# A change to a kernel

A Trainium2 kernel in Tile for eight cores. Each change is traced through the code before it is run; then its result is given, and at the end why.

## The inputs

From the reference program:

~~~python
D_MODEL = 1024
BATCH = 1
SEQ = 512
DEPTH = 2
GRID_W = 64
CTX_LEN = 256
N_MIXERS = 4
NORM_EPS = 1e-6
ROPE_THETA = 10000.0
HEAD_DIM = 64
BLOCK = 128
NEG_INF = -1e30
DIFF_HEADS = D_MODEL // (2 * HEAD_DIM)
DIFF_V_DIM = 2 * HEAD_DIM
DIFF_QK_WIDTH = 2 * DIFF_HEADS * HEAD_DIM
DIFF_V_WIDTH = DIFF_HEADS * DIFF_V_DIM
SHORT_CONV_W = 3
WIN_Q_HEADS = D_MODEL // HEAD_DIM
WIN_KV_HEADS = 4
WIN_GROUP = WIN_Q_HEADS // WIN_KV_HEADS
WINDOW = 128
SPAN = BLOCK + 2 * WINDOW
CONF_CONV_W = 31
D_FF = -(-(8 * D_MODEL) // (3 * 256)) * 256
kernel_name = "hybrid_interleaved_diffusion_block"
_drawn_inputs = setup_float32
def setup_float32(seed: int = 0) -> dict:
    key = jax.random.key(0)
    keys = iter(jax.random.split(key, 48))
    def nrm(shape, std):
        return jax.random.normal(next(keys), shape, jnp.float32) * std
    def gain(shape):
        return 1.0 + nrm(shape, 0.05)
    d = D_MODEL
    n_a, n_b, n_c, n_d = (_n_layers_of(k) for k in range(N_MIXERS))
    return {
        "x": nrm((BATCH, SEQ, d), 1.0),
        "c": nrm((BATCH, d), 1.0),
        "ctx": nrm((BATCH, CTX_LEN, d), 1.0),
        "c_ctx": nrm((d,), 1.0),
        "ada_w": nrm((DEPTH, d, 6 * d), 0.5 * d ** -0.5),
        "ada_b": nrm((DEPTH, 6 * d), 0.02),
        "norm1": gain((DEPTH, d)),
        "norm2": gain((DEPTH, d)),
        "ffn_w_gate_up": nrm((DEPTH, d, 2 * D_FF), d ** -0.5),
        "ffn_w_down": nrm((DEPTH, D_FF, d), D_FF ** -0.5),
        "diff_w_qkv": nrm((n_a, d, 2 * DIFF_QK_WIDTH + DIFF_V_WIDTH), d ** -0.5),
        "diff_w_o": nrm((n_a, DIFF_V_WIDTH, d), DIFF_V_WIDTH ** -0.5),
        "diff_q_norm": gain((n_a, HEAD_DIM)),
        "diff_k_norm": gain((n_a, HEAD_DIM)),
        "diff_lam_q1": nrm((n_a, HEAD_DIM), 0.1),
        "diff_lam_k1": nrm((n_a, HEAD_DIM), 0.1),
        "diff_lam_q2": nrm((n_a, HEAD_DIM), 0.1),
        "diff_lam_k2": nrm((n_a, HEAD_DIM), 0.1),
        "diff_subln": gain((n_a, DIFF_V_DIM)),
        "sc_w_in": nrm((n_b, d, 3 * d), d ** -0.5),
        "sc_conv_w": nrm((n_b, SHORT_CONV_W, d), SHORT_CONV_W ** -0.5),
        "sc_w_out": nrm((n_b, d, d), d ** -0.5),
        "win_w_qkv": nrm((n_c, d, (WIN_Q_HEADS + 2 * WIN_KV_HEADS) * HEAD_DIM), d ** -0.5),
        "win_w_o": nrm((n_c, d, d), d ** -0.5),
        "win_q_norm": gain((n_c, HEAD_DIM)),
        "win_k_norm": gain((n_c, HEAD_DIM)),
        "win_sink": nrm((n_c, WIN_Q_HEADS), 0.5),
        "cf_w_pw1": nrm((n_d, d, 2 * d), d ** -0.5),
        "cf_b_pw1": nrm((n_d, 2 * d), 0.01),
        "cf_dw_w": nrm((n_d, CONF_CONV_W, d), CONF_CONV_W ** -0.5),
        "cf_dw_b": nrm((n_d, d), 0.01),
        "cf_ln_g": gain((n_d, d)),
        "cf_ln_b": nrm((n_d, d), 0.01),
        "cf_w_pw2": nrm((n_d, d, d), d ** -0.5),
        "cf_b_pw2": nrm((n_d, d), 0.01),
    }
def setup_float32(seed=0):
    import zlib
    import numpy as np
    out = dict(_drawn_inputs(seed))
    spreads = {}
    factors = {'diff_q_norm': 8.0,
     'diff_k_norm': 8.0,
     'diff_lam_q1': 200.0,
     'diff_lam_k1': 3.383,
     'diff_lam_q2': 3.51,
     'diff_subln': 4.124,
     'norm2': 3.703}
    for name, (base, spread) in spreads.items():
        noise = np.random.default_rng([zlib.crc32(name.encode()), seed]).standard_normal(out[name].shape)
        drawn = base * np.exp(spread * noise) if base else spread * noise
        out[name] = jnp.asarray(drawn.astype(out[name].dtype))
    for name, factor in factors.items():
        out[name] = (out[name] * factor).astype(out[name].dtype)
    return out
def setup_inputs():
    return {k: jnp.asarray(v).astype(jnp.bfloat16) for k, v in setup_float32(0).items()}
~~~

## The kernel

This version passes the check below. Parts that the changes do not touch are left out, as marked.

~~~python
from contextlib import ExitStack
import math
import numpy as np
import ml_dtypes
import concourse.bass as bass
from concourse import mybir
BF = mybir.dt.bfloat16
F32 = mybir.dt.float32
HF = mybir.dt.float16
ACT = mybir.ActivationFunctionType
ALU = mybir.AluOpType
AX = mybir.AxisListType
ENG = mybir.EngineType
NOSYNC = mybir.DependencyInfo(mybir.DependencyClass.NoSync, mybir.DependencyReason.DATA)
SYNC = mybir.DependencyInfo(mybir.DependencyClass.Sync, mybir.DependencyReason.DATA)
P = 128
NC = 8
GROUPS = [list(range(NC))]
EPS = 1e-6
LAM_INIT = 0.2
TAB_LE = "natural_log_exp_and_others"
TAB_SILU = "silu_and_others"
def input_shard_spec():
    return {"ffn_w_down": (None, ("core_a", "core_b", "hbm"), None)}
def _const_tables():
    m = np.zeros((P, 4, P), np.float32)
    m[:, 0] = np.eye(P)
    for i in range(P):
        if ((i % 64) // 16) % 2 == 0:
            m[i + 16, 1, i] = -1.0
        else:
            m[i - 16, 1, i] = 1.0
    m[:64, 2, :64] = 1.0
    m[64:, 2, 64:] = 1.0
    m[:, 3] = 1.0
    inv = 10000.0 ** (-np.arange(16, dtype=np.float64) / 16)
    ang = np.zeros((P, 64))
    for p in range(P):
        ang[p] = np.arange(64) * inv[p % 16]
    cs = np.stack([np.cos(ang), np.sin(ang)], axis=1).astype(np.float32)
    return m.astype(ml_dtypes.bfloat16), cs
def kernel(tc, ins, outs):
    with tc.manual_schedule(engines={ENG.PE}):
        _body(tc, ins, outs)
def _body(tc, ins, outs):
    nc = tc.nc
    out = outs[0]
    cm_np, ct_np = _const_tables()
    cm_d = nc.inline_tensor(cm_np, name="constmats")
    ct_d = nc.inline_tensor(ct_np, name="ropetab")
    es = ExitStack()
    sb = es.enter_context(tc.sbuf_pool(name="sb", bufs=1))
    pg = es.enter_context(tc.psum_pool(name="pg", bufs=2))
    sp_cm = tc.sbuf_pool(name="sp", bufs=1)
    pools = [sp_cm.__enter__()]
    def T(shape, dt, name):
        return pools[0].tile(shape, dt, name=name, tag=name)
    def K(shape, dt, name):
        return sb.tile(shape, dt, name=name)
    def after(inst, prev, kind=NOSYNC):
        tc.add_manual_dep(inst.ins, prev.ins.name, kind, reason="order")
    gates = {}
    def gate(name, inst):
        for l in gates.get(name, ()):
            after(l, inst, SYNC)
    queue = []
    def ld(dst, src, win=None, lim=3):
        l = nc.sync.dma_start(out=dst, in_=src)
        if queue:
            after(l, queue[-1])
        if len(queue) >= lim:
            after(l, queue[-lim], SYNC)
        queue.append(l)
        if win:
            gates.setdefault(win, []).append(l)
        return l
# ... lines 77 to 117 stand in the diff
    for h in range(8):
        a_src = ins["ada_w"][bass.ds(pid // 4, 1), h * 128:(h + 1) * 128, bass.ds((pid % 4) * 1536, 1536)]
        ld(ada1[:, h:h + 1, :], a_src.rearrange("o k c -> (o k) c"))
    wo = K([P, 8, 1024], BF, "wo")
    for h in range(8):
        ld(wo[:, h:h + 1, :], kp(ins["diff_w_o"][0][h * P:(h + 1) * P, :]))
    wgu, wd = [], []
    def load_ffn(l, win=None):
        g = K([P, 8, 704], BF, f"wgu{l}")
        for j in range(4):
            for q in range(2):
                ld(g[:, 2 * j:2 * j + 2, q * 352:(q + 1) * 352],
                   kp(ins["ffn_w_gate_up"][l][256 * j:256 * j + 256, bass.ds(pid * 352 + q * 2816, 352)]), win)
        d = K([P, 3, 1024], BF, f"wd{l}")
        for j in range(3):
            w = 96 if j == 2 else 128
            ld(d[0:w, j, :], ins["ffn_w_down"][l][j * P:j * P + w, :], win)
        wgu.append(g)
        wd.append(d)
    load_ffn(0, "O")
    win = K([P, 8, 384], BF, "win")
    for j in range(3):
        for q in range(2):
            ld(win[:, 4 * q:4 * q + 4, j * 128:(j + 1) * 128], kp(ins["sc_w_in"][0][512 * q:512 * q + 512, bass.ds(pid * 128 + j * 1024, 128)]), "A")
    wout = K([P, 8, 1024], BF, "wout")
    for h in range(8):
        ld(wout[:, h:h + 1, :], kp(ins["sc_w_out"][0][h * P:(h + 1) * P, :]), "A")
    load_ffn(1, "B")
    ident, perm, bones, ones = (cm[:, j, :] for j in range(4))
    epst = K([P, 2], F32, "epst")
    nc.vector.memset(epst[:, 0:1], EPS)
    nc.vector.memset(epst[:, 1:2], -math.log(8.0))
    zz = K([P, 512], BF, "zz")
    nc.vector.memset(zz[:], 0.0)
    def warm(n, w=512):
        pw = pg.tile([P, 512], F32, name="pw", tag="bk")
        for _ in range(n):
            nc.tensor.matmul(pw[:, 0:w], lhsT=zz[:, 0:P], rhs=zz[:, 0:w], start=True, stop=True)
    def gather(dst, src, pat="R p f -> S p R f"):
        with tc.collective(replica_groups=GROUPS, shared_outs=[dst], sems=1) as cc:
            (s,) = cc.sems
            inc = cc.remote_dma_broadcast_einops(dst, src, remote_sem=s, repeat=pat)
            cc.wait_inc(s, inc, acquire=[dst])
            return cc.last_trigger
    def alltoall(dst, src):
        with tc.collective(replica_groups=GROUPS, shared_outs=[dst], sems=1) as cc:
            (s,) = cc.sems
            inc = cc.remote_dma_broadcast_einops(dst, src, remote_sem=s, rearrange="R p S f -> S p R f")
            cc.wait_inc(s, inc, acquire=[dst])
            return cc.last_trigger
# ... lines 168 to 182 stand in the diff
                                 start=(k == 0), stop=(k == 7))
# ... lines 184 to 336 stand in the diff
                st[i] = dict(sm=T([P, 8], F32, f"sm{i}"), dd=T([P, 2, P], BF, f"dd{i}"), e=[])
            sm = st[i]["sm"]
            S = pb.tile([P, 1024], F32, name="S", tag="S")
            for lo, hi in ((0, 512), (512, 768)):
                nc.tensor.matmul(S[:, lo:hi], lhsT=qT[64 * m:64 * m + 64, i * P:(i + 1) * P], rhs=kT[64 * m:64 * m + 64, lo:hi],
                                 start=True, stop=True)
            nc.vector.tensor_reduce(out=sm[:, m:m + 1], in_=S[:, 0:768], axis=AX.X, op=ALU.max, negate=True)
# ... lines 344 to 354 stand in the diff
                for m in range(2):
                    nc.tensor.matmul(pt[:, kt * P:(kt + 1) * P], lhsT=st[i]["e"][m][:, kt * P:(kt + 1) * P], rhs=st[i]["dd"][:, m, :],
                                     start=(m == 0), stop=(m == 1))
            at = T([P, 6, P], BF, f"at{i}")
            st[i]["at"] = at
            atf = at[:].rearrange("p k q -> p (k q)")
# ... lines 361 to 371 stand in the diff
            nc.tensor.matmul(pos[:, 0:256], lhsT=ones, rhs=osq[:, c], start=True, stop=True)
# ... lines 373 to 407 stand in the diff
        onorm(1)
        nc.vector.tensor_tensor(out=mod[:].rearrange("p a b c -> p (a b c)"), in0=mB[:].rearrange("p r j -> p (r j)"), in1=abT, op=ALU.add)
        for l in range(2):
            nc.vector.scalar_tensor_tensor(out=S2[:, l, :], in0=mod[:, l, 4, :], scalar=1.0, in1=n2T[:, 8 * l:8 * l + 8], op0=ALU.add, op1=ALU.mult)
        nc.vector.scalar_tensor_tensor(out=S1b[:], in0=mod[:, 1, 1, :], scalar=1.0, in1=n1T[:, 8:16], op0=ALU.add, op1=ALU.mult)
    sp_cm.__exit__(None, None, None)
    pools[0] = es.enter_context(tc.sbuf_pool(name="sl", bufs=1, reuse_waits="tile"))
    oall = K([P, 8, 64], BF, "oall")
    trig = alltoall(oall[:], oTn[:].rearrange("p (s t) -> p s t", s=8))
    gate("O", trig)
    pf = es.enter_context(tc.psum_pool(name="pf", bufs=6, reuse_waits="tile"))
    def fb(name, dt=F32, shape=None):
        return pf.tile(shape or [P, 512], dt, name=name, tag="bk")
    last_exp = [None]
    tables = []
    class Norm:
        def __init__(self, h, nm):
            self.h, self.nm, self.n = h, nm, 0
            self.sq = T([P, 8, 64], BF, "nsq")
            self.pss = pg.tile([P, 512], F32, name="nss", tag="bk")
        def square(self, f):
            nc.scalar.activation(self.sq[:, f:f + 2, :], self.h[:, f:f + 2, :], ACT.Square)
        def add(self, f):
            for k in (f, f + 1):
                nc.tensor.matmul(self.pss[:, 0:64], lhsT=ones, rhs=self.sq[:, k, :], start=(self.n == 0), stop=(self.n == 7))
                self.n += 1
        def send(self, S, sh):
            h = self.h
            r = T([P, 64], F32, "nr")
            ln = nc.scalar.activation(r[:], self.pss[:, 0:64], ACT.Ln, bias=epst[:, 0:1], scale=1.0 / 1024)
            if tables:
                after(ln, tables[-1])
            last_exp[0] = nc.scalar.activation(r[:], r[:], ACT.Exp, scale=-0.5)
            pieces = [(0, 2), (2, 4), (4, 8)]
            dst = [T([P, 8, hi - lo, 64], BF, f"nag{lo}") for lo, hi in pieces]
            ta = [T([P, hi - lo, 64], F32, f"nt{lo}") for lo, hi in pieces]
            aa = [T([P, hi - lo, 64], BF, f"na{lo}") for lo, hi in pieces]
            with tc.collective(replica_groups=GROUPS, shared_outs=[t[:] for t in dst], sems=len(pieces)) as cc:
                incs = []
                for q, (lo, hi) in enumerate(pieces):
                    nc.vector.tensor_tensor(out=ta[q][:], in0=h[:, lo:hi, :], in1=r[:].unsqueeze(1).broadcast_to([P, hi - lo, 64]), op=ALU.mult)
                    for f in range(lo, hi):
                        if q < 2 or f % 2:
                            nc.vector.tensor_scalar(out=aa[q][:, f - lo, :], in0=ta[q][:, f - lo, :], scalar1=S[:, f:f + 1],
                                                    scalar2=sh[:, f:f + 1], op0=ALU.mult, op1=ALU.add)
                        else:
                            last_exp[0] = nc.scalar.activation(aa[q][:, f - lo, :], ta[q][:, f - lo, :], ACT.Identity,
                                                               bias=sh[:, f:f + 1], scale=S[:, f:f + 1])
                    incs.append(cc.remote_dma_broadcast_einops(dst[q][:].rearrange("p r f t -> p r (f t)"),
                                                               aa[q][:].rearrange("p f t -> p (f t)"), remote_sem=cc.sems[q],
                                                               repeat="R p f -> S p R f"))
                self.trigger = cc.last_trigger
                for q in range(len(pieces)):
                    cc.wait_inc(cc.sems[q], incs[q], acquire=[dst[q][:].rearrange("p r f t -> p r (f t)")])
            return [(lo, hi, dst[q]) for q, (lo, hi) in enumerate(pieces)]
    def out_proj(w, act_in, hin, gate_, nm):
        hn = K([P, 8, 64], F32, "h" + nm)
        nrm = Norm(hn, nm)
        for f in range(0, 8, 2):
            py = fb("py" + nm, shape=[P, 2, 64])
            for q in range(2):
                for k in range(8):
                    nc.tensor.matmul(py[:, q, :], lhsT=w[:, k, (f + q) * P:(f + q + 1) * P], rhs=act_in[:, k, :], start=(k == 0), stop=(k == 7))
            for q in range(2):
                nc.vector.scalar_tensor_tensor(out=hn[:, f + q, :], in0=py[:, q, :], scalar=gate_[:, f + q:f + q + 1],
                                               in1=hin[:, f + q, :], op0=ALU.mult, op1=ALU.add)
            nrm.square(f)
            if f:
                nrm.add(f - 2)
        nrm.add(6)
        return hn, nrm
    COLS = [(0, 128), (128, 256), (256, 352)]
    def ffn(l, ag, finish):
        pgs = [fb(f"pgu{j}") for j in range(6)]
        act = []
        with tc.issue_after(last_exp[0].ins):
            pl = nc.scalar.preload_act_table_set(TAB_SILU)
        for lo, hi, t in ag:
            for j in (0, 3, 1, 4, 2, 5):
                c0, c1 = COLS[j % 3]
                o = 352 * (j // 3)
                for k in range(lo, hi):
                    nc.tensor.matmul(pgs[j][0:c1 - c0, :], lhsT=wgu[l][:, k, o + c0:o + c1], rhs=t[:, :, k - lo, :],
                                     start=(k == 0), stop=(k == 7))
        for j in range(3):
# ... lines 493 to 495 left out
            after(si, pl)
            a = T([P, 512], BF, f"act{j}")
            nc.vector.tensor_tensor(out=a[0:w], in0=sg[0:w], in1=pgs[3 + j][0:w], op=ALU.mult)
            act.append((a, w))
        g2 = mod[:, l, 5, :]
        if l == 0:
            with tc.issue_after(si.ins):
                tables.append(nc.scalar.preload_act_table_set(TAB_LE))
        pieces = [(0, 2), (2, 4), (4, 6), (6, 8)]
        snd = [T([P, 8, hi - lo, 64], BF, f"snd{lo}") for lo, hi in pieces]
        rcv = [T([P, 8, hi - lo, 64], BF, f"rcv{lo}") for lo, hi in pieces]
        def mm(pd, ft, j):
            a, w = act[j]
            nc.tensor.matmul(pd[:], lhsT=wd[l][0:w, j, ft * P:(ft + 1) * P], rhs=a[0:w], start=(j == 0), stop=(j == 2))
        def evac(pd, ft):
            q = ft // 2
            dst = snd[q][:, :, ft % 2, :]
            src = pd[:].rearrange("p (s t) -> p s t", s=8)
            if ft == 7:
                nc.scalar.activation(dst[:, 0:4, :], src[:, 0:4, :], ACT.Copy, scale=g2[:, ft:ft + 1])
                nc.vector.tensor_scalar(out=dst[:, 4:8, :], in0=src[:, 4:8, :], scalar1=g2[:, ft:ft + 1], scalar2=None, op0=ALU.mult)
            elif ft % 2 == 1:
                nc.scalar.activation(dst, src, ACT.Copy, scale=g2[:, ft:ft + 1])
            else:
                nc.vector.tensor_scalar(out=dst, in0=src, scalar1=g2[:, ft:ft + 1], scalar2=None, op0=ALU.mult)
        def summed(q):
            lo, hi = pieces[q]
            pr = fb("prs", shape=[P, hi - lo, 64])
            for r in range(8):
                nc.tensor.matmul(pr[:], lhsT=ident, rhs=rcv[q][:, r, :, :], start=(r == 0), stop=(r == 7))
            return pr
        with tc.collective(replica_groups=GROUPS, shared_outs=[t[:] for t in rcv], sems=len(pieces)) as cc:
            incs = []
            pds = [pg.tile([P, 512], F32, name="pd", tag="bk") for _ in range(2)]
            for ft in range(2):
                mm(pds[ft], ft, 0)
                mm(pds[ft], ft, 1)
            for ft in range(8):
                if ft < 2:
                    mm(pds[ft], ft, 2)
                    pd = pds[ft]
                else:
                    pd = fb("pd")
                    for j in range(3):
                        mm(pd, ft, j)
                evac(pd, ft)
                if ft % 2:
                    q = ft // 2
                    incs.append(cc.remote_dma_broadcast_einops(rcv[q][:].rearrange("p r f t -> p r (f t)"),
                                                               snd[q][:].rearrange("p s f t -> p s (f t)"), remote_sem=cc.sems[q],
                                                               rearrange="R p S f -> S p R f"))
# ... lines 547 to 550 left out
    h1, nrm = out_proj(wo, oall, h0, mod[:, 0, 2, :], "1")
    ag = nrm.send(S2[:, 0, :], mod[:, 0, 3, :])
    gate("A", nrm.trigger)
    warm(12)
    h2 = K([P, 8, 64], F32, "h2")
    nrm2 = []
    def fin0(q, piece, pr):
        lo, hi = piece
        if q == 0:
            nrm2.append(Norm(h2, "2"))
        nc.vector.tensor_tensor(out=h2[:, lo:hi, :], in0=pr[:], in1=h1[:, lo:hi, :], op=ALU.add)
        nrm2[0].square(lo)
        if q:
            nrm2[0].add(lo - 2)
        if q == 3:
            nrm2[0].add(lo)
    ffn(0, ag, fin0)
    ag = nrm2[0].send(S1b[:], mod[:, 1, 0, :])
    gate("B", nrm2[0].trigger)
    warm(10)
    pcv = [fb(f"pcv{j}") for j in range(3)]
    for lo, hi, t in ag:
        for j in (1, 2, 0):
            for k in range(lo, hi):
                nc.tensor.matmul(pcv[j][:], lhsT=win[:, k, j * P:(j + 1) * P], rhs=t[:, :, k - lo, :], start=(k == 0), stop=(k == 7))
    csb = T([P, 512], F32, "csb")
    nc.scalar.copy(csb[:], pcv[1][:])
# ... lines 578 to 580 left out
    nc.vector.tensor_tensor(out=cu[:, 1:513], in0=pcv[2][:], in1=csb[:], op=ALU.mult)
    bsb = T([P, 512], F32, "bsb")
    nc.scalar.copy(bsb[:], pcv[0][:])
    gg = T([P, 512], BF, "gg")
    for hf in range(2):
# ... lines 586 to 588 left out
        nc.vector.tensor_tensor(out=gg[:, 256 * hf:256 * hf + 256], in0=pcc[:, 0:256], in1=bsb[:, 256 * hf:256 * hf + 256], op=ALU.mult)
    gall = K([P, 8, 64], BF, "gall")
    alltoall(gall[:], gg[:].rearrange("p (s t) -> p s t", s=8))
    warm(5)
    h3, nrm = out_proj(wout, gall, h2, mod[:, 1, 2, :], "4")
    ag = nrm.send(S2[:, 1, :], mod[:, 1, 3, :])
    warm(12)
    hb = K([P, 8, 64], BF, "hb")
    oas = []
    def fin1(q, piece, pr):
        lo, hi = piece
        nc.vector.tensor_tensor(out=hb[:, lo:hi, :], in0=pr[:], in1=h3[:, lo:hi, :], op=ALU.add)
        pot = fb("pot", BF, [P, 1024])
        for k in range(lo, hi):
            nc.tensor.transpose(pot[0:64, (k - lo) * P:(k - lo + 1) * P], hb[:, k, :], ident)
# ... lines 604 to 606 left out
        oas.append((ob, oa))
    ffn(1, ag, fin1)
    with tc.collective(replica_groups=GROUPS, shared_outs=[oa[:] for _, oa in oas], sems=4) as cc:
        incs = []
        for q, (ob, oa) in enumerate(oas):
            incs.append(cc.remote_dma_broadcast_einops(oa[:], ob[:], remote_sem=cc.sems[q], repeat="R p f -> S p R f"))
        for q, (ob, oa) in enumerate(oas):
            cc.wait_inc(cc.sems[q], incs[q], acquire=[oa[:]])
    for q, (ob, oa) in enumerate(oas):
        nc.sync.dma_start(out=out[0, :, q * 256:(q + 1) * 256].rearrange("(r t) c -> t r c", r=8), in_=oa[:])
    es.close()
~~~

## The check

Each version is built for the chip and then run in the instruction-level simulator with its race detector on. The run must end, and the outputs must be finite and agree with the reference within bounds. A version can fail by a data race, a semaphore race, a deadlock, NaN or inf, wrong values, a read of memory that it has not written, or a refusal by the build. The simulator fills memory that was never written with NaN and refuses most reads of bytes that still belong to an earlier tile. Tile gives a tile its slot at its first write; tiles of one tag take their slots in the order in which the code first writes them, while other ready work may be reordered; a deadlock over slots is found when the kernel is built.

## Change 1, to the kernel above

~~~diff
--- before.py
+++ after.py
@@ -77,41 +77,39 @@
     def kp(src):
         return src.rearrange("(k p) c -> p k c", p=P)
     nc.scalar.preload_act_table_set(TAB_LE)
-    cc2 = T([P, 2, 8], BF, "cc2")
-    with nc.allow_non_contiguous_dma("conditioning vectors, features on partitions"):
-        nc.scalar.dma_start(out=cc2[:, 0, :], in_=ins["c"][0].rearrange("(k p) -> p k", p=P))
-        nc.scalar.dma_start(out=cc2[:, 1, :], in_=ins["c_ctx"][:].rearrange("(k p) -> p k", p=P))
     xa = T([P, 6, 1024], BF, "xa")
     cm = K([P, 4, P], BF, "cm")
     ada0 = T([P, 8, 256], BF, "ada0")
-    va = T([112, P], BF, "va")
+    va = T([P, P], BF, "va")
+    vb = T([24, P], BF, "vb")
     ct = T([P, 2, 64], F32, "ct")
+    wqkv = T([P, 8, 384], BF, "wqkv")
+    W = ins["diff_w_qkv"][0]
     xsrc = ins["x"][0].rearrange("(a p) c -> p a c", p=P)
-    ld(xa[:, 0:2, :], xsrc[:, 0:2, :], lim=99)
+    ld(xa[:, 0:1, :], xsrc[:, 0:1, :], lim=99)
+    nc.scalar.dma_start(out=va[112:120], in_=ins["c"][0].rearrange("(k p) -> k p", p=P))
+    nc.scalar.dma_start(out=va[120:128], in_=ins["c_ctx"][:].rearrange("(k p) -> k p", p=P))
+    nc.scalar.dma_start(out=cm[:], in_=cm_d[:])
+    nc.scalar.dma_start(out=va[0:16], in_=ins["norm1"].rearrange("l (k p) -> (l k) p", p=P))
+    nc.scalar.dma_start(out=va[16:112], in_=ins["ada_b"].rearrange("l (k p) -> (l k) p", p=P))
+    nc.scalar.dma_start(out=ct[:], in_=ct_d[:])
     pid = nc.sync.partition_id()
     ld(ada0[:], kp(ins["ada_w"][0][:, bass.ds(pid * 256, 256)]), lim=99)
+    ld(xa[:, 1:2, :], xsrc[:, 1:2, :], lim=99)
     ld(xa[:, 2:4, :], xsrc[:, 2:4, :], lim=99)
-    nc.gpsimd.dma_start(out=cm[:], in_=cm_d[:])
-    nc.gpsimd.dma_start(out=va[0:16], in_=ins["norm1"].rearrange("l (k p) -> (l k) p", p=P))
-    nc.gpsimd.dma_start(out=va[16:112], in_=ins["ada_b"].rearrange("l (k p) -> (l k) p", p=P))
-    nc.gpsimd.dma_start(out=ct[:], in_=ct_d[:])
-    wqkv = T([P, 8, 384], BF, "wqkv")
-    W = ins["diff_w_qkv"][0]
-    for j in range(2):
+    ld(vb[0:16], ins["norm2"].rearrange("l (k p) -> (l k) p", p=P), lim=99)
+    ld(vb[16:17], ins["diff_subln"][:], lim=99)
+    ld(vb[17:18].rearrange("o (a c) -> o a c", a=2), ins["diff_q_norm"][0:1, :].unsqueeze(1).broadcast_to([1, 2, 64]), lim=99)
+    ld(vb[18:19].rearrange("o (a c) -> o a c", a=2), ins["diff_k_norm"][0:1, :].unsqueeze(1).broadcast_to([1, 2, 64]), lim=99)
+    ld(vb[19:22], ins["sc_conv_w"][0][:, bass.ds(pid * P, P)], lim=99)
+    for j, n in enumerate(("diff_lam_q1", "diff_lam_q2", "diff_lam_k1", "diff_lam_k2")):
+        ld(vb[22 + j // 2:23 + j // 2, 64 * (j % 2):64 * (j % 2) + 64], ins[n][0:1, :], lim=99)
+    for j in (1, 0):
         for m in range(2):
             c0 = j * 128 + 64 * m
-            ld(wqkv[:, :, c0:c0 + 64], kp(W[:, bass.ds(pid * 64 + (j * 1024 + m * 512), 64)]), "mA", lim=99 if j == 0 else 3)
-    ld(xa[:, 4:6, :], ins["ctx"][0].rearrange("(a p) c -> p a c", p=P), "mA")
+            ld(wqkv[:, :, c0:c0 + 64], kp(W[:, bass.ds(pid * 64 + (j * 1024 + m * 512), 64)]), lim=99 if j else 3)
     ld(wqkv[:, :, 256:384], kp(W[:, bass.ds(pid * 128 + 2048, 128)]))
-    vb = T([22, P], BF, "vb")
-    lamv = T([P, 4, 64], BF, "lamv")
-    ld(vb[0:16], ins["norm2"].rearrange("l (k p) -> (l k) p", p=P), lim=8)
-    ld(vb[16:17], ins["diff_subln"][:], lim=8)
-    ld(vb[17:18].rearrange("o (a c) -> o a c", a=2), ins["diff_q_norm"][0:1, :].unsqueeze(1).broadcast_to([1, 2, 64]), lim=8)
-    ld(vb[18:19].rearrange("o (a c) -> o a c", a=2), ins["diff_k_norm"][0:1, :].unsqueeze(1).broadcast_to([1, 2, 64]), lim=8)
-    ld(vb[19:22], ins["sc_conv_w"][0][:, bass.ds(pid * P, P)], lim=8)
-    for j, n in enumerate(("diff_lam_q1", "diff_lam_k1", "diff_lam_q2", "diff_lam_k2")):
-        ld(lamv[:, j, :], ins[n][0:1, :].broadcast_to([P, 64]), lim=8)
+    ld(xa[:, 4:6, :], ins["ctx"][0].rearrange("(a p) c -> p a c", p=P))
     xo = T([64, 1024], BF, "xo")
     ld(xo[:], ins["x"][0, bass.ds(pid * 64, 64), :])
     ada1 = T([P, 8, 1536], BF, "ada1")
@@ -168,15 +166,20 @@
     with tc.psum_pool(name="pa", bufs=6) as pa:
         def bank(name, dt=F32, shape=None, pool=None):
             return (pool or pa).tile(shape or [P, 512], dt, name=name, tag="bk")
-        ccf = cc2[:].rearrange("p a k -> p (a k)")
+        warm(6)
+        pv = bank("pv", BF, [P, 1024], pg)
+        nc.tensor.transpose(pv[:, 0:128], va[:], ident)
+        vaT = K([P, P], F32, "vaT")
+        nc.vector.tensor_copy(vaT[:], pv[:, 0:128])
+        n1T, abT, ccf = vaT[:, 0:16], vaT[:, 16:112], vaT[:, 112:128]
         e16 = T([P, 16], F32, "e16")
-        nc.scalar.activation(e16[:], ccf, ACT.Exp, scale=-1.0)
+        nc.scalar.activation(e16[:], pv[:, 112:128], ACT.Exp, scale=-1.0)
         nc.vector.tensor_scalar(out=e16[:], in0=e16[:], scalar1=1.0, scalar2=None, op0=ALU.add)
         nc.vector.reciprocal(e16[:], e16[:])
         cT = T([P, 2, 8], HF, "cT")
         nc.vector.tensor_tensor(out=cT[:].rearrange("p a k -> p (a k)"), in0=ccf, in1=e16[:], op=ALU.mult)
-        warm(10)
-        pm = bank("pm")
+        warm(3)
+        pm = bank("pm", pool=pg)
         for j in range(2):
             for k in range(8):
                 nc.tensor.matmul(pm[:, 2 * j:2 * j + 2], lhsT=ada0[:, k, j * 128:(j + 1) * 128], rhs=cT[:, :, k],
@@ -184,153 +187,180 @@
         mA_s = T([P, 4], F32, "mA_s")
         nc.vector.tensor_copy(mA_s[:], pm[:, 0:4])
         mA = T([P, 8, 4], F32, "mA")
-        trig = gather(mA[:], mA_s[:])
-        gate("mA", trig)
-        pv = bank("pv", BF, [P, 1024])
-        nc.tensor.transpose(pv[:, 0:112], va[:], ident[0:112, 0:112])
-        vaT = K([P, 112], F32, "vaT")
-        nc.vector.tensor_copy(vaT[:], pv[:, 0:112])
-        n1T, abT = vaT[:, 0:16], vaT[:, 16:112]
-        warm(8)
+        gather(mA[:], mA_s[:])
         cs = T([P, 2, 8, 64], F32, "cs")
-        exps = []
         for p0 in (0, 32, 64, 96):
             sl = slice(p0, p0 + 32)
             if p0 % 64 == 0:
                 src = ct[sl, :, 0:8].unsqueeze(3).broadcast_to([32, 2, 8, 64])
             else:
                 src = ct[sl].unsqueeze(2).broadcast_to([32, 2, 8, 64])
-            exps.append(nc.gpsimd.tensor_copy(cs[sl], src))
-        after(exps[0], trig)
+            nc.gpsimd.tensor_copy(cs[sl], src)
         cos, sin = (cs[:, j].rearrange("p r c -> p (r c)") for j in range(2))
         xt = [xa[:, i, :] for i in range(6)]
         ss = T([P, 6], F32, "ss")
         rr = T([P, 6], F32, "rr")
         dg = T([P, 6, P], HF, "dg")
         junk = T([P, 2, 1024], BF, "junk")
-        for i in range(6):
-            if i % 2 == 0:
-                nc.scalar.activation(junk[:, 0, :], xt[i], ACT.Square, accum_out=ss[:, i:i + 1])
-            else:
-                nc.vector.scalar_tensor_tensor(out=junk[:, 1, :], in0=xt[i], scalar=1.0, in1=xt[i],
-                                               op0=ALU.mult, op1=ALU.mult, accum_out=ss[:, i:i + 1])
-            if i % 2:
-                lo, hi = i - 1, i + 1
-                nc.scalar.activation(rr[:, lo:hi], ss[:, lo:hi], ACT.Ln, bias=epst[:, 0:1], scale=1.0 / 1024)
-                nc.scalar.activation(rr[:, lo:hi], rr[:, lo:hi], ACT.Exp, scale=-0.5)
-                for q in range(lo, hi):
-                    nc.vector.tensor_scalar(out=dg[:, q, :], in0=ident, scalar1=rr[:, q:q + 1], scalar2=None, op0=ALU.mult)
-        mAv = mA[:].rearrange("p r (j c) -> p (r j) c", c=2)
-        sh1, S1 = [], []
-        for c in range(2):
-            s = T([P, 8], F32, f"sh1_{c}")
-            nc.vector.tensor_tensor(out=s[:], in0=mAv[:, 0:8, c], in1=abT[:, 0:8], op=ALU.add)
-            S = T([P, 8], F32, f"S1_{c}")
-            nc.vector.tensor_tensor(out=S[:], in0=mAv[:, 8:16, c], in1=abT[:, 8:16], op=ALU.add)
-            nc.vector.scalar_tensor_tensor(out=S[:], in0=S[:], scalar=1.0, in1=n1T[:, 0:8], op0=ALU.add, op1=ALU.mult)
-            sh1.append(s)
-            S1.append(S)
         aT = T([P, 8, 512], HF, "aT")
         acT = T([P, 8, 256], HF, "acT")
-        def flip(k, lo, hi, dst, c, px, o):
-            w = (hi - lo) * P
-            for i in range(lo, hi):
-                nc.tensor.matmul(px[:, o + (i - lo) * P:o + (i - lo + 1) * P], lhsT=xt[i][:, k * P:(k + 1) * P],
-                                 rhs=dg[:, i, :], start=True, stop=True)
-        def modulate(k, w, dst, c, px, o):
-            if k % 2 == 0:
-                nc.scalar.activation(dst[:, k, :], px[:, o:o + w], ACT.Identity, bias=sh1[c][:, k:k + 1], scale=S1[c][:, k:k + 1])
-            else:
-                nc.vector.tensor_scalar(out=dst[:, k, :], in0=px[:, o:o + w], scalar1=S1[c][:, k:k + 1],
-                                        scalar2=sh1[c][:, k:k + 1], op0=ALU.mult, op1=ALU.add)
+        def stats(lo):
+            for i in (lo, lo + 1):
+                if i % 2 == 0:
+                    nc.scalar.activation(junk[:, 0, :], xt[i], ACT.Square, accum_out=ss[:, i:i + 1])
+                else:
+                    nc.vector.scalar_tensor_tensor(out=junk[:, 1, :], in0=xt[i], scalar=1.0, in1=xt[i],
+                                                   op0=ALU.mult, op1=ALU.mult, accum_out=ss[:, i:i + 1])
+            hi = lo + 2
+            nc.scalar.activation(rr[:, lo:hi], ss[:, lo:hi], ACT.Ln, bias=epst[:, 0:1], scale=1.0 / 1024)
+            nc.scalar.activation(rr[:, lo:hi], rr[:, lo:hi], ACT.Exp, scale=-0.5)
+            for q in range(lo, hi):
+                nc.vector.tensor_scalar(out=dg[:, q, :], in0=ident, scalar1=rr[:, q:q + 1], scalar2=None, op0=ALU.mult)
+        def flip(lo):
+            for k in range(0, 8, 2):
+                px = bank("px")
+                for kk in range(2):
+                    for i in range(2):
+                        o = (2 * kk + i) * P
+                        nc.tensor.matmul(px[:, o:o + P], lhsT=xt[lo + i][:, (k + kk) * P:(k + kk + 1) * P],
+                                         rhs=dg[:, lo + i, :], start=True, stop=True)
+                dst = (acT[:, k:k + 2, :] if lo == 4 else aT[:, k:k + 2, lo * P:lo * P + 256])
+                src = px[:].rearrange("p (k t) -> p k t", k=2)
+                if k % 4 == 0:
+                    nc.scalar.copy(dst, src)
+                else:
+                    nc.vector.tensor_copy(dst, src)
+        stats(0)
+        warm(3)
+        flip(0)
+        stats(2)
+        pv2 = bank("pv2", BF, [P, 1024], pg)
+        nc.tensor.transpose(pv2[:, 0:24], vb[:], ident[0:24, 0:24])
+        vbT = K([P, 24], F32, "vbT")
+        nc.vector.tensor_copy(vbT[:], pv2[:, 0:24])
+        n2T = vbT[:, 0:16]
+        subT, qnT, knT, cwT = vbT[:, 16:17], vbT[:, 17:18], vbT[:, 18:19], vbT[:, 19:22]
+        warm(2)
+        flip(2)
+        mAv = mA[:].rearrange("p r (j c) -> p (r j) c", c=2)
+        sh1 = T([P, 8, 2], HF, "sh1")
+        S1 = T([P, 8, 2], F32, "S1")
+        nc.vector.tensor_tensor(out=S1[:], in0=mAv[:, 8:16, :], in1=abT[:, 8:16].unsqueeze(2).broadcast_to([P, 8, 2]), op=ALU.add)
+        nc.vector.scalar_tensor_tensor(out=S1[:], in0=S1[:], scalar=1.0, in1=n1T[:, 0:8].unsqueeze(2).broadcast_to([P, 8, 2]),
+                                       op0=ALU.add, op1=ALU.mult)
+        nc.vector.tensor_tensor(out=sh1[:], in0=mAv[:, 0:8, :], in1=abT[:, 0:8].unsqueeze(2).broadcast_to([P, 8, 2]), op=ALU.add)
+        Wl = T([P, 8, 384], HF, "Wl")
+        Wc = T([P, 8, 256], HF, "Wc")
+        def wscale(dst, src, s, c, hi):
+            for k in range(8):
+                nc.vector.tensor_scalar(out=dst[:, k, :], in0=src[:, k, :], scalar1=s[:, k, c:c + 1], scalar2=None, op0=ALU.mult)
+        for c0, c1 in ((128, 256), (0, 128), (256, 384)):
+            wscale(Wl[:, :, c0:c1], wqkv[:, :, c0:c1], S1, 0, 0)
+        stats(4)
+        wscale(Wc, wqkv[:, :, 128:384], S1, 1, 0)
+        pbi = bank("pbi", pool=pg)
         for k in range(8):
-            px = bank("px")
-            flip(k, 0, 4, aT, 0, px, 0)
-            modulate(k, 512, aT, 0, px, 0)
+            nc.tensor.matmul(pbi[:, 0:2], lhsT=wqkv[:, k, 128:256], rhs=sh1[:, k, :], start=(k == 0), stop=(k == 7))
+        for k in range(8):
+            nc.tensor.matmul(pbi[:, 2:3], lhsT=wqkv[:, k, 0:128], rhs=sh1[:, k, 0:1], start=(k == 0), stop=(k == 7))
         kT = T([P, 768], HF, "kT")
         qT = T([P, 512], HF, "qT")
-        def proj(col, src, w, nm):
+        bi = T([P, 4], F32, "bi")
+        nc.vector.tensor_copy(bi[:, 0:3], pbi[:, 0:3])
+        bk, bkc, bq = bi[:, 0:1], bi[:, 1:2], bi[:, 2:3]
+        nc.gpsimd.tensor_tensor(out=bi[:, 3:4], in0=bkc, in1=knT, op=ALU.mult)
+        gm = T([P, 2, 2, P], BF, "gm")
+        for j, g in enumerate((knT, qnT)):
+            nc.gpsimd.tensor_scalar(out=gm[:, j], in0=cm[:, 0:2, :], scalar1=g, scalar2=None, op0=ALU.mult)
+        def proj(w, src, n, nm):
             pq = bank("pq" + nm)
             for k in range(8):
-                nc.tensor.matmul(pq[:, 0:w], lhsT=wqkv[:, k, col:col + 128], rhs=src[:, k, :], start=(k == 0), stop=(k == 7))
+                nc.tensor.matmul(pq[:, 0:n], lhsT=w[:, k, :], rhs=src[:, k, :], start=(k == 0), stop=(k == 7))
             return pq
-        def head_norm1(pq, w, gain, nm, rope):
-            sq = T([P, w], BF, "sq" + nm)
-            nc.scalar.activation(sq[:], pq[:, 0:w], ACT.Square)
-            if not rope:
-                return sq, None, None
-            u = T([P, w], HF, "u" + nm)
-            v = T([P, w], HF, "v" + nm)
-            nc.vector.scalar_tensor_tensor(out=u[:], in0=pq[:, 0:w], scalar=gain, in1=cos, op0=ALU.mult, op1=ALU.mult)
-            nc.vector.scalar_tensor_tensor(out=v[:], in0=pq[:, 0:w], scalar=gain, in1=sin, op0=ALU.mult, op1=ALU.mult)
+        def head_norm1(pq, n, b, nm):
+            sq = T([P, n], BF, "sq" + nm)
+            nc.scalar.activation(sq[:], pq[:, 0:n], ACT.Square, bias=b)
+            if nm == "c":
+                u = T([P, n], F32, "u" + nm)
+                nc.scalar.activation(u[:], pq[:, 0:n], ACT.Identity, bias=bi[:, 3:4], scale=knT)
+                return sq, u
+            u = T([P, n], HF, "u" + nm)
+            v = T([P, n], HF, "v" + nm)
+            nc.vector.scalar_tensor_tensor(out=u[:], in0=pq[:, 0:n], scalar=b, in1=cos, op0=ALU.add, op1=ALU.mult)
+            nc.vector.scalar_tensor_tensor(out=v[:], in0=pq[:, 0:n], scalar=b, in1=sin, op0=ALU.add, op1=ALU.mult)
             return sq, u, v
-        def head_norm2(pq, w, gain, nm, dst, suv, bias):
-            sq, u, v = suv
+        def head_norm2(n, nm, dst, suv, bias, j=0):
             pss = bank("pss" + nm)
-            nc.tensor.matmul(pss[:, 0:w], lhsT=bones, rhs=sq[:], start=True, stop=True)
-            r = T([P, w], F32, "r" + nm)
-            nc.scalar.activation(r[:], pss[:, 0:w], ACT.Ln, bias=epst[:, 0:1], scale=1.0 / 64)
+            nc.tensor.matmul(pss[:, 0:n], lhsT=bones, rhs=suv[0][:], start=True, stop=True)
+            r = T([P, n], F32, "r" + nm)
+            nc.scalar.activation(r[:], pss[:, 0:n], ACT.Ln, bias=epst[:, 0:1], scale=1.0 / 64)
             nc.scalar.activation(r[:], r[:], ACT.Exp, scale=-0.5, bias=bias)
-            if u is None:
-                nc.vector.scalar_tensor_tensor(out=dst, in0=pq[:, 0:w], scalar=gain, in1=r[:], op0=ALU.mult, op1=ALU.mult)
+            if nm == "c":
+                nc.gpsimd.tensor_tensor(out=dst, in0=suv[1][:], in1=r[:], op=ALU.mult)
                 return
             pr = bank("pr" + nm)
-            nc.tensor.matmul(pr[:, 0:w], lhsT=ident, rhs=u[:], start=True, stop=False)
-            nc.tensor.matmul(pr[:, 0:w], lhsT=perm, rhs=v[:], start=False, stop=True)
-            nc.vector.tensor_tensor(out=dst, in0=pr[:, 0:w], in1=r[:], op=ALU.mult)
-        pv2 = bank("pv2", BF, [P, 1024], pg)
-        nc.tensor.transpose(pv2[:, 0:22], vb[:], ident[0:22, 0:22])
-        vbT = K([P, 22], F32, "vbT")
-        nc.vector.tensor_copy(vbT[:], pv2[:, 0:22])
-        n2T = vbT[:, 0:16]
-        subT, qnT, knT, cwT = vbT[:, 16:17], vbT[:, 17:18], vbT[:, 18:19], vbT[:, 19:22]
-        pqq = proj(0, aT, 512, "q")
-        hq = head_norm1(pqq, 512, qnT, "q", True)
-        pqk = proj(128, aT, 512, "k")
-        hk = head_norm1(pqk, 512, knT, "k", True)
-        for k in range(0, 8, 2):
-            px = bank("px")
-            for o in range(2):
-                flip(k + o, 4, 6, acT, 1, px, 256 * o)
-                modulate(k + o, 256, acT, 1, px, 256 * o)
-        head_norm2(pqq, 512, qnT, "q", qT[:], hq, epst[:, 1:2])
+            nc.tensor.matmul(pr[:, 0:n], lhsT=gm[:, j, 0, :], rhs=suv[1][:], start=True, stop=False)
+            nc.tensor.matmul(pr[:, 0:n], lhsT=gm[:, j, 1, :], rhs=suv[2][:], start=False, stop=True)
+            nc.vector.tensor_tensor(out=dst, in0=pr[:, 0:n], in1=r[:], op=ALU.mult)
+        pqk = proj(Wl[:, :, 128:256], aT, 512, "k")
+        hk = head_norm1(pqk, 512, bk, "k")
+        flip(4)
+        pqq = proj(Wl[:, :, 0:128], aT, 512, "q")
+        hq = head_norm1(pqq, 512, bq, "q")
+        pqc = proj(Wc[:, :, 0:128], acT, 256, "c")
+        hc = head_norm1(pqc, 256, bkc, "c")
+        pbv = bank("pbv", pool=pg)
+        for c in range(2):
+            for k in range(8):
+                nc.tensor.matmul(pbv[0:1, c * P:(c + 1) * P], lhsT=sh1[:, k, c:c + 1], rhs=wqkv[:, k, 256:384], start=(k == 0), stop=(k == 7))
+        brow = T([1, 2, P], HF, "brow")
+        nc.scalar.copy(brow[:].rearrange("o c f -> o (c f)"), pbv[0:1, 0:256])
+        head_norm2(512, "k", kT[:, 0:512], hk, 0.0, 0)
+        head_norm2(256, "c", kT[:, 512:768], hc, 0.0)
         vv = T([P, 6, P], BF, "vv")
-        def vproj(lo, hi, src, o):
+        def vproj(lo, hi, src, w, c, o):
             pvv = bank("pvv")
             for i in range(lo, hi):
+                d = pvv[:, (i - lo) * P:(i - lo + 1) * P]
                 for k in range(8):
-                    nc.tensor.matmul(pvv[:, (i - lo) * P:(i - lo + 1) * P], lhsT=src[:, k, (i - o) * P:(i - o + 1) * P],
-                                     rhs=wqkv[:, k, 256:384], start=(k == 0), stop=(k == 7))
+                    nc.tensor.matmul(d, lhsT=src[:, k, (i - o) * P:(i - o + 1) * P], rhs=w[:, k, :], start=(k == 0), stop=False)
+                nc.tensor.matmul(d, lhsT=cm[0:1, 3, :], rhs=brow[:, c, :], start=False, stop=True)
             nc.scalar.copy(vv[:, lo:hi, :].rearrange("p a c -> p (a c)"), pvv[:, 0:(hi - lo) * P])
-        vproj(0, 4, aT, 0)
-        head_norm2(pqk, 512, knT, "k", kT[:, 0:512], hk, 0.0)
-        pqc = proj(128, acT, 256, "c")
-        hc = head_norm1(pqc, 256, knT, "c", False)
-        vproj(4, 6, acT, 4)
-        head_norm2(pqc, 256, knT, "c", kT[:, 512:768], hc, 0.0)
+        vproj(0, 2, aT, Wl[:, :, 256:384], 0, 0)
+        head_norm2(512, "q", qT[:], hq, epst[:, 1:2], 1)
+        vproj(2, 4, aT, Wl[:, :, 256:384], 0, 0)
+        vproj(4, 6, acT, Wc[:, :, 128:256], 1, 4)
         lam = K([P, 8], F32, "lam")
-        lj = T([P, 64], F32, "lj")
+        lq = T([P, 2], F32, "lq")
+        onef = T([P, P], F32, "onef")
+        nc.gpsimd.memset(onef[:], 1.0)
+        nc.gpsimd.memset(lq[:], 0.0)
         for j in range(2):
-            nc.vector.scalar_tensor_tensor(out=lj[:], in0=lamv[:, 2 * j, :], scalar=1.0, in1=lamv[:, 2 * j + 1, :],
-                                           op0=ALU.mult, op1=ALU.mult, accum_out=lam[:, j:j + 1])
-        nc.scalar.activation(lam[:, 0:2], lam[:, 0:2], ACT.Exp)
+            sl = slice(64 * j, 64 * j + 64)
+            nc.gpsimd.tensor_tensor(out=lq[sl, j:j + 1], in0=vbT[sl, 22:23], in1=vbT[sl, 23:24], op=ALU.mult)
+        pl = bank("pl", pool=pg)
+        nc.tensor.matmul(pl[:, 0:2], lhsT=onef[:], rhs=lq[:], start=True, stop=True)
+        nc.scalar.activation(lam[:, 0:2], pl[:, 0:2], ACT.Exp)
         nlam, Li, nlL, epsL = lam[:, 2:3], lam[:, 4:5], lam[:, 5:6], lam[:, 6:7]
         nc.vector.scalar_tensor_tensor(out=nlam, in0=lam[:, 1:2], scalar=-LAM_INIT, in1=lam[:, 0:1], op0=ALU.add, op1=ALU.subtract)
         nc.vector.scalar_tensor_tensor(out=lam[:, 3:4], in0=nlam, scalar=-1.0, in1=nlam, op0=ALU.mult, op1=ALU.max)
-        nc.vector.tensor_scalar(out=lam[:, 3:4], in0=lam[:, 3:4], scalar1=1.0, scalar2=None, op0=ALU.max)
+        nc.gpsimd.tensor_scalar(out=lam[:, 3:4], in0=lam[:, 3:4], scalar1=1.0, scalar2=None, op0=ALU.max)
         nc.vector.reciprocal(Li, lam[:, 3:4])
-        nc.vector.tensor_tensor(out=nlL, in0=nlam, in1=Li, op=ALU.mult)
+        nc.gpsimd.tensor_tensor(out=nlL, in0=nlam, in1=Li, op=ALU.mult)
         nc.vector.scalar_tensor_tensor(out=epsL, in0=Li, scalar=EPS, in1=Li, op0=ALU.mult, op1=ALU.mult)
         g08 = K([P, 1], F32, "g08")
-        nc.vector.tensor_scalar(out=g08[:], in0=subT, scalar1=1.0 - LAM_INIT, scalar2=None, op0=ALU.mult)
+        nc.gpsimd.tensor_scalar(out=g08[:], in0=subT, scalar1=1.0 - LAM_INIT, scalar2=None, op0=ALU.mult)
     oTn = K([P, 512], BF, "oTn")
     mod = K([P, 2, 6, 8], F32, "mod")
     S2 = K([P, 2, 8], F32, "S2")
     S1b = K([P, 8], F32, "S1b")
     h0 = K([P, 8, 64], F32, "h0")
     dw = K([P, 3, P], BF, "dw")
+    mB_s = T([P, 12], F32, "mB_s")
+    mB = K([P, 8, 12], F32, "mB")
+    ro = T([P, 512], F32, "ro")
+    osq = T([P, 512], BF, "osq")
     with tc.psum_pool(name="pb", bufs=2, reuse_waits="tile") as pb, tc.psum_pool(name="pb1", bufs=1, reuse_waits="tile") as pb1:
-        po = pg.tile([P, 512], F32, name="po", tag="bk")
         st = {}
         def scores(i, m):
             if m == 0:
@@ -344,11 +374,12 @@
             e = T([P, 768], BF, f"e{i}_{m}")
             nc.scalar.activation(e[:], S[:, 0:768], ACT.Exp, bias=sm[:, m:m + 1], scale=1.0, accum_out=sm[:, 2 + m:3 + m])
             st[i]["e"].append(e)
-            if m == 1:
-                nc.vector.reciprocal(sm[:, 4:6], sm[:, 2:4])
-                for mm in range(2):
-                    nc.gpsimd.tensor_scalar(out=st[i]["dd"][:, mm, :], in0=ident, scalar1=sm[:, 4 + mm:5 + mm],
-                                            scalar2=(Li if mm == 0 else nlL), op0=ALU.mult, op1=ALU.mult)
+        def weights(i):
+            sm = st[i]["sm"]
+            nc.vector.reciprocal(sm[:, 4:6], sm[:, 2:4])
+            for mm in range(2):
+                nc.vector.tensor_scalar(out=st[i]["dd"][:, mm, :], in0=ident, scalar1=sm[:, 4 + mm:5 + mm],
+                                        scalar2=(Li if mm == 0 else nlL), op0=ALU.mult, op1=ALU.mult)
         def combine(i):
             pt = pb1.tile([P, 1024], F32, name="pt", tag="pt")
             for kt in range(6):
@@ -361,11 +392,13 @@
             nc.scalar.copy(atf[:, 0:512], pt[:, 0:512])
             nc.vector.tensor_copy(atf[:, 512:768], pt[:, 512:768])
         def values(i):
+            if i == 0:
+                st["po"] = pg.tile([P, 512], F32, name="po", tag="bk")
+            po = st["po"]
             for kt in range(6):
                 nc.tensor.matmul(po[:, i * P:(i + 1) * P], lhsT=vv[:, kt, :], rhs=st[i]["at"][:, kt, :], start=(kt == 0), stop=(kt == 5))
-        ro = T([P, 512], F32, "ro")
-        osq = T([P, 512], BF, "osq")
         def onorm(hf):
+            po = st["po"]
             c = slice(256 * hf, 256 * hf + 256)
             nc.scalar.activation(osq[:, c], po[:, c], ACT.Square)
             pos = pg.tile([P, 512], F32, name="pos", tag="bk")
@@ -373,35 +406,43 @@
             nc.scalar.activation(ro[:, c], pos[:, 0:256], ACT.Ln, bias=epsL, scale=1.0 / 128)
             nc.scalar.activation(ro[:, c], ro[:, c], ACT.Exp, scale=-0.5)
             nc.vector.scalar_tensor_tensor(out=oTn[:, c], in0=po[:, c], scalar=g08[:, 0:1], in1=ro[:, c], op0=ALU.mult, op1=ALU.mult)
+        def modpart(c):
+            if c == 0:
+                st["pm2"] = pg.tile([P, 512], F32, name="pm2", tag="bk")
+            for j in range(3 * c, 3 * c + 3):
+                for k in range(8):
+                    nc.tensor.matmul(st["pm2"][:, j:j + 1], lhsT=ada1[:, k, j * 128:(j + 1) * 128], rhs=cT[:, 0, k:k + 1],
+                                     start=(k == 0), stop=(k == 7))
         scores(0, 0)
         scores(0, 1)
-        scores(1, 0)
-        combine(0)
-        scores(1, 1)
         pxo = pg.tile([P, 1024], BF, name="pxo", tag="bk")
         for k in range(8):
             nc.tensor.transpose(pxo[:, k * 64:(k + 1) * 64], xo[:, k * P:(k + 1) * P], ident[0:64, 0:64])
-        nc.vector.tensor_copy(h0[:].rearrange("p k t -> p (k t)"), pxo[:, 0:512])
+        nc.scalar.copy(h0[:].rearrange("p k t -> p (k t)"), pxo[:, 0:512])
+        scores(1, 0)
+        weights(0)
+        scores(1, 1)
+        combine(0)
         scores(2, 0)
+        weights(1)
         values(0)
+        scores(2, 1)
+        modpart(0)
         combine(1)
-        scores(2, 1)
-        pm2 = pg.tile([P, 512], F32, name="pm2", tag="bk")
-        for j in range(12):
-            for k in range(8):
-                nc.tensor.matmul(pm2[:, j:j + 1], lhsT=ada1[:, k, j * 128:(j + 1) * 128], rhs=cT[:, 0, k:k + 1],
-                                 start=(k == 0), stop=(k == 7))
-        mB_s = T([P, 12], F32, "mB_s")
-        nc.vector.tensor_copy(mB_s[:], pm2[:, 0:12])
-        mB = K([P, 8, 12], F32, "mB")
-        gather(mB[:], mB_s[:])
+        scores(3, 0)
+        weights(2)
+        modpart(1)
         values(1)
-        scores(3, 0)
+        scores(3, 1)
+        modpart(2)
         combine(2)
-        scores(3, 1)
-        onorm(0)
+        weights(3)
+        modpart(3)
         values(2)
         combine(3)
+        nc.vector.tensor_copy(mB_s[:], st["pm2"][:, 0:12])
+        gather(mB[:], mB_s[:])
+        onorm(0)
         for j in range(3):
             nc.gpsimd.tensor_scalar(out=dw[:, j, :], in0=ident, scalar1=cwT[:, j:j + 1], scalar2=1.0, op0=ALU.mult, op1=ALU.mult)
         values(3)
~~~

### Trace

1. The hunks, in order.
- Loads: `cc2` and `lamv` go. `va` grows to [128,128], rows 112:128 holding `c` and `c_ctx`. `vb` grows to 24 rows, 22:24 holding the lambda vectors. Four gpsimd DMAs move to scalar, and the "mA" gate and its loads' `win` are dropped.
- Conditioning: `va` is transposed first, `ccf` is `vaT[:, 112:128]`, and `pm`/`pv` sit in `pg`.
- Attention input: normalised x goes untouched into `aT`/`acT`. The modulation folds into `Wl`/`Wc`, with biases `bi` and `brow` and gains in `gm`. Lambda comes from an fp32 matmul into `pl`.
- Attention loop: `weights` splits from `scores`, `po` is made inside `values`, `modpart` splits the 12 columns, and `mB_s`, `mB`, `ro`, `osq` move up.

2. Are all rows of `va` written before `nc.tensor.transpose(pv[:, 0:128], va[:], ident)`? norm1 fills 0:16, ada_b 16:112 (2·48 rows), `c` 112:120, `c_ctx` 120:128, which is 128 rows. Column 112+8a+k of `vaT` holds feature k·128+p of vector a, the "(a k)" order that `cT` takes. The ACT queue issues these DMAs, but Tile's dependency on `va` carries the wait for their completion.

3. `vb`: norm2 0:16, subln 16, q gain 17, k gain 18, conv 19:22. For j=0..3 the row is 22, 22, 23, 23 and the column 0, 64, 0, 64, giving q1|q2 in row 22 and k1|k2 in row 23. All 24 rows by 128 columns are covered, and `ident[0:24, 0:24]` matches. `lq` is zeroed, then [0:64,0] gets q1·k1 and [64:128,1] gets q2·k2. A ones matmul sums each column over partitions, so `lam[:,0:2]` keeps its old meaning. Both inputs of each product start in the same quadrant.

4. Does dropping `gate("mA", ...)` lose an ordering that correctness needs? Those gates delayed loads into `wqkv` and `xa[:,4:6]`, which nobody had read yet. The readers `stats(4)` and `wscale` depend on those tiles themselves. With no "mA" key registered and the call gone, nothing dangles. `after(exps[0], trig)` only delayed `cs`.

5. Modulation algebra. Before: W·(x·r·S1+sh1). Now `Wl[:,k,:]` is `wqkv` times `S1[:,k,0:1]`, input feature k on partitions, so the scale lands on the contraction row. `pbi[:,0:2]` is the key weight against `sh1` for both conditions, and `pbi[:,2:3]` is the query against condition 0. `Wc` covers columns 128:384, so 0:128 is keys and 128:256 values, as `proj` and `vproj(4,6)` slice them. Value bias: `lhsT=cm[0:1,3,:]` is a row of ones and `brow[:, c, :]` a row at partition 0. Each group runs start at k=0, eight products, then the bias with stop.

6. `mAv` is [P,16,2]: blocks 0:8 shift, 8:16 scale, c last, as `pm[:, 2*j:2*j+2]` writes it. `abT[:,8:16]` and `n1T[:,0:8]` broadcast over c. The shapes agree.

7. Does moving the gain into `gm` change the rotation? The matmul contracts over p, so `gm[p,0,i]` gives gain[i]·u[i], and `gm[p,1,i]` gives perm[p,i]·gain[p]·v[p]. That equals the old product with gain applied before `perm`. The gain came from bf16, so multiplying it by 0 or ±1 is exact. Context keys: `Identity` with scale `knT` and bias `bkc*knT` is gain·(pq+b); the square uses `bias=b`. GpSimd reads `bi`, `vbT`, `cm`, `suv[1]` and `r`, all SBUF, so the Trainium skill's ban on GpSimd touching PSUM is kept.

8. `flip(lo)`: for k=0, o is 0,128,256,384 and the view "p (k t)" gives t=256 per feature block, written to `aT[:, k:k+2, lo*P:lo*P+256]`. lo=0 and 2 fill 512 columns; lo=4 fills `acT`. The last trip, k=6, fills blocks 6 and 7.

9. PSUM slots: `pa` 6 plus `pg` 2 is 8 banks, then `pb` 4, `pb1` 2, `pg` 2. PE keeps program order. Rotation of `pg`: pw, pv, pw, pm, pw, pv2, pw, pbi, pbv, pl, pxo, po, pm2, pos, pos. The hard point is `po` held until `onorm(1)` while `pm2` lives over four parts. `pm2` takes the slot of `pxo`, freed by the `h0` copy. The first `pos` needs `pm2` freed, and `nc.vector.tensor_copy(mB_s[:], st["pm2"][:, 0:12])` stands before `onorm(0)` and depends only on earlier PE work. The second `pos` waits for the first's Ln. No cycle.

10. `pa` order: px, pqk, px, pqq, pqc, pss, pr, pvv. Each reader needs earlier PE results or `bi`, whose `pbi` matmuls precede `pqk`. `weights(i)` stands before `combine(i)` for i=0 (after `scores(1,0)`), 1, 2 and 3, and `values(i)` follows `combine(i)` each time. `modpart(0..3)` writes columns 0–11.

11. Accumulation bits: `first_mm` clears a whole bank on the quadrants written. In `pm2`, `po`, `pbi`, `pbv` and `pvv` each group finishes before the next starts in that bank, and cleared bits leave data. Reads of `po` by `onorm(0)` beside `values(3)` share a bank; Tile serialises two engines on one tensor's bank.

12. Space, bytes per partition with 32-byte padding. `sp`: loads and conditioning to `mA` 50432; `cs` to `acT` 22080; `sh1`, `S1`, `Wl`, `Wc`, `kT`, `qT`, `bi`, `gm` 13952; head norms 12800; `brow`, `vv`, `lq`, `onef` 2592; `mB_s`, `ro`, `osq` 3136; `sm`, `dd`, `e`, `at` 20608. Sum 125600. `sb` tiles first written up to the end of attention: 81184. Together 206784, under the skill's approximate 208 KiB (212992).

13. `oall`, h1, h2, h3, `hb`, `gall` add 9216 to `sb`, giving 216000 if reserved beside `sp`, over that figure. They are first written after `sp_cm.__exit__`, and a tile gets its slot at its first write, so the printed code does not force the overlap. This remains the main doubt, since the pool's reservation is not visible.

14. Number types: fp16 holds normalised x and scaled weights easily. The matmuls mix BF with HF as `wqkv` with `aT` did. `onef` and `lq` are both fp32, and the skill allows fp32 matmul loads. `exp` of the lambda sums sees the same arguments as before.

15. Weighing: no wrong index, unwritten row or slot cycle was found. The riskiest access is the first `pos` taking the `pm2` slot, closed by the `mB_s` copy standing ahead of `onorm(0)`. The residual risk is a refusal for SBUF space. The forecast is a pass.

Verdict before the run: it passes the check (chance of passing: 66 in 100).

### Result

The version was refused by the build.

~~~text
ValueError: Not enough space for pool "sp" with 122.65625 kb per partition, max_allocated=0 in MemoryType.SB. There was 119.5625 kb per partition left
Pool allocated at kernel.py:64
~~~

## Trying a fix

Step 13's doubt is the fault: `sp` needs 122.65625 kb, step 12's 125600 bytes, against 119.5625 kb left, or 122432, because `sb` is reserved whole. A repair must free 3168 bytes. The discarded `junk` takes 4096 and can live in `acT`, which is unread until `flip(4)` fills it.

~~~diff
--- before.py
+++ after.py
@@ -202,7 +202,7 @@
         rr = T([P, 6], F32, "rr")
         dg = T([P, 6, P], HF, "dg")
-        junk = T([P, 2, 1024], BF, "junk")
         aT = T([P, 8, 512], HF, "aT")
         acT = T([P, 8, 256], HF, "acT")
+        junk = acT[:].rearrange("p (a k) t -> p a (k t)", a=2)
         def stats(lo):
             for i in (lo, lo + 1):
~~~

`sp` falls to 121504 bytes, 928 below the 122432 left. All `stats` writes precede the `flip(4)` copies in the code, and Tile orders overlapping writes; the squares fit fp16 and their sums go to `ss`. The view adds write dependencies but no cycle. The remaining risk is a fault the refusal hid, such as the two Pool writes of `lq` or an error bound. A pass is likely. Chance of passing: 82 in 100.

The patched version passed the check.

The pass confirms that 121504 bytes fit and that `acT` can take the discarded squares. The patched version was not run on a chip. It cures the fault for the check and gives up no part of the change: the `flip(4)` matmuls already wait through `dg` for both `stats(4)` sums. The forecast's "two Pool writes of `lq`" is false: one `memset` and two products make three.

## Why change 1 failed

The deciding rule, read off the refusal, is that "sb" is reserved with all its tiles while "sp" is placed. With only step 12's 81184 bytes taken from 212992, 131808 would be left and "sp" would fit. With step 13's 9216 late bytes taken too, 122592 are left, within 160 bytes of the 122432 that the message reports; the printed code does not account for those 160. The kernel before the change was protected only by a smaller "sp": the change adds 12544 bytes net to it, chiefly `Wl` (6144) and `Wc` (4096). Before it, "sp" needed 113056 bytes and about 122496 were left.

On a chip. The build refuses this version, so no program exists and nothing reaches a chip.

The trace in hindsight. Step 13 went wrong: "They are first written after `sp_cm.__exit__`, and a tile gets its slot at its first write, so the printed code does not force the overlap." Its 216000 was right for the tiles it counted, and already over the limit.

The slot rule says when a tile takes a place inside its pool. It was stretched, unchecked, to the size the pool itself reserves. In the printed code `sb` is opened once on `es`, before `sp`, and closes only at `es.close()`, so its late tiles belong to a pool that is open throughout the life of `sp`. The excess of 3008 bytes over 212992 should have decided the forecast as a refusal rather than be left as "the main doubt". Step 12's comparison with 81184 used a partial size of `sb`.

To carry over. When a change adds tiles to one pool that is open inside another, add the full sizes of both, counting the outer pool's tiles that are first written after the inner pool has closed. A total over the limit by a few KiB is a forecast of refusal, not a residual doubt.
